# A change to a kernel

A Trainium2 kernel in raw Bass for eight cores. Each change is traced through the code before it is run; then its result is given, and at the end why.

## The inputs

From the reference program:

~~~python
D_MODEL = 1024
BATCH = 8
SEQ = 2048
DEPTH = 2
DEC_BATCH = 128
DEC_SEQ = 1
PAST_LEN = 16384
PAGE_SIZE = 128
D_A = D_MODEL
N_GROUPS_A = 4
CHUNK = 128
D_B = D_MODEL
CONV_W = 3
D_C = D_MODEL
POOL_WINDOWS = (2, 4, 8, 16)
N_GROUPS_C = len(POOL_WINDOWS)
G_C = D_C // N_GROUPS_C
POOL_BUF = max(POOL_WINDOWS) - 1
D_FF = 4 * D_MODEL
N_BRANCH = 3
ALPHA = float((2 * DEPTH) ** 0.25)
BETA = float((8 * DEPTH) ** -0.25)
LN_EPS = 1e-5
IN_SPLITS = (D_A, 2 * D_A, 2 * D_A + D_B, 2 * D_A + 2 * D_B, 2 * D_A + 3 * D_B, 2 * D_A + 3 * D_B + D_C)
D_IN = 2 * D_A + 3 * D_B + D_C + N_BRANCH * D_MODEL
kernel_name = "hybrid_gmlp_conv_pool_decoder_step"
def setup_inputs(seed: int = 0) -> dict:
    key = jax.random.key(seed)
    ks = jax.random.split(key, 24)
    f32 = jnp.float32
    nrm = lambda k, shape, s: (jax.random.normal(k, shape, f32) * s).astype(f32)
    return {
        'x_prompt': nrm(ks[0], (BATCH, SEQ, D_MODEL), 1.0),
        'x_sample': nrm(ks[1], (DEC_BATCH, DEC_SEQ, D_MODEL), 1.0),
        'state_conv': nrm(ks[2], (DEPTH, DEC_BATCH, CONV_W - 1, D_B), 1.0),
        'state_pool': nrm(ks[3], (DEPTH, DEC_BATCH, POOL_BUF, D_C), 1.0),
        'w_in': nrm(ks[4], (DEPTH, D_MODEL, D_IN), D_MODEL ** -0.5),
        'lnv_g': 1.0 + nrm(ks[5], (DEPTH, D_A), 0.02),
        'lnv_b': nrm(ks[6], (DEPTH, D_A), 0.02),
        'w_spatial': nrm(ks[7], (DEPTH, N_GROUPS_A, CHUNK, CHUNK), CHUNK ** -0.5),
        'b_spatial': 1.0 + nrm(ks[8], (DEPTH, N_GROUPS_A, CHUNK), 0.02),
        'w_proj_a': nrm(ks[9], (DEPTH, D_A, D_MODEL), BETA * D_A ** -0.5),
        'conv_w': nrm(ks[10], (DEPTH, CONV_W, D_B), CONV_W ** -0.5),
        'conv_b': nrm(ks[11], (DEPTH, D_B), 0.02),
        'w_proj_b': nrm(ks[12], (DEPTH, D_B, D_MODEL), BETA * D_B ** -0.5),
        'w_pool': nrm(ks[13], (DEPTH, N_GROUPS_C, G_C, G_C), G_C ** -0.5),
        'pool_scale': 0.5 + nrm(ks[14], (DEPTH, D_C), 0.1),
        'w_proj_c': nrm(ks[15], (DEPTH, D_C, D_MODEL), BETA * D_C ** -0.5),
        'w_o': nrm(ks[16], (DEPTH, D_MODEL, D_MODEL), BETA * D_MODEL ** -0.5),
        'ln1_g': 1.0 + nrm(ks[17], (DEPTH, D_MODEL), 0.02),
        'ln1_b': nrm(ks[18], (DEPTH, D_MODEL), 0.02),
        'w_ff1': nrm(ks[19], (DEPTH, D_MODEL, D_FF), D_MODEL ** -0.5),
        'w_ff2': nrm(ks[20], (DEPTH, D_FF, D_MODEL), BETA * D_FF ** -0.5),
        'ln2_g': 1.0 + nrm(ks[21], (DEPTH, D_MODEL), 0.02),
        'ln2_b': nrm(ks[22], (DEPTH, D_MODEL), 0.02),
    }
~~~

## The kernel

This version passes the check below. Parts that the changes do not touch are left out, as marked.

~~~python
import numpy as np
from contextlib import ExitStack
import concourse.bass as bass
import concourse.mybir as mybir
from concourse.bass_utils import run_bass_kernel_spmd
F32 = mybir.dt.float32
BF16 = mybir.dt.bfloat16
AF = mybir.ActivationFunctionType
ALU = mybir.AluOpType
D = 1024
DEPTH = 2
NCORE = 8
SEQ = 2048
NSAMP = 16
NPASS = 2
PT = SEQ // NPASS
# ... lines 17 to 26 stand in the diff
NPV = 7
class Buf:
    __slots__ = ("name", "lw", "rd")
    def __init__(self, name, init=None):
        self.name = name
        self.lw = dict(init) if init else {}
        self.rd = {}
def _merge(dst, src):
# ... lines 35 to 39 left out
class Sched:
# ... lines 41 to 47 left out
    def add(self, eng, emit, reads=(), writes=(), dma=False):
        op = Op()
        op.emit = emit
        op.dma = dma
        raw, other = {}, {}
        for b in reads:
            _merge(raw, b.lw)
        for b in writes:
            _merge(other, b.lw)
            _merge(other, b.rd)
        if dma:
            i = self.dma_n[eng] % self.NDMASEM
            self.dma_n[eng] += 1
            key = ("dma", eng, i)
            n = self.dma_cnt.get(key, 0)
            if n > 0:
                _merge(other, {key: 16 * n})
            self.dma_cnt[key] = n + 1
            tok = (key, 16 * (n + 1))
        else:
            self.cnt[eng] += 1
            tok = (eng, self.cnt[eng])
        op.raw, op.other, op.tok = raw, other, tok
        t = {tok[0]: tok[1]}
        for b in writes:
            b.lw = dict(t)
            b.rd = {}
        for b in reads:
            _merge(b.rd, t)
        self.ops[eng].append(op)
        return tok
# ... lines 79 to 128 left out
def _host_consts():
# ... lines 130 to 133 left out
    bands = np.zeros((128, 12, 128), np.float32)
    for g, w in enumerate(POOL_W):
# ... lines 136 to 139 left out
        bands[:, g * 3 + 0, :] = main
        bands[:, g * 3 + 1, :] = first
        bands[:, g * 3 + 2, :] = halo
    sel = np.zeros((128, 2, 4, SP_), np.float32)
    i8w = np.zeros((128, 4, SP_), np.float32)
    for g, w in enumerate(POOL_W):
        for b in range(SP_):
# ... lines 147 to 150 left out
    return ident, mask, bands, sel, i8w
def build_nc():
    nc = bass.Bass("TRN2", target_bir_lowering=False)
    es = ExitStack()
    def din(name, shape):
        return nc.dram_tensor(name, list(shape), F32, kind="ExternalInput").ap()
    def dout(name, shape):
        return nc.dram_tensor(name, list(shape), F32, kind="ExternalOutput").ap()
# ... lines 159 to 179 left out
    c_sel = din("c_sel", [128, 2 * 4 * SP_])
    c_i8w = din("c_i8w", [128, 4 * SP_])
# ... lines 182 to 190 left out
    def sb(name, shape, dt=F32):
        return es.enter_context(nc.sbuf_tensor(name, list(shape), dt))
# ... lines 193 to 199 left out
    NFT = 6
    ftmp = sb("ftmp", [128, NFT, 512])
    zbuf = sb("zbuf", [128, 3, 514])
    zsb = sb("zsb", [128, 8, SP_, 3])
    xctm = sb("xctm", [128, 4, D], BF16)
    xccar = sb("xccar", [128, D], BF16)
    zcar = sb("zcar", [128, 8, 2])
# ... lines 207 to 212 left out
    bands = sb("bands", [128, 12, 128], BF16)
    selb = sb("selb", [128, 2, 4, SP_], BF16)
    i8wb = sb("i8wb", [128, 4, SP_], BF16)
    WsT = sb("WsT", [128, 4, 128], BF16)
    WsS = sb("WsS", [128, 4, SP_], BF16)
    Bias2 = sb("Bias2", [128, 8, 128])
    Bias2s = sb("Bias2s", [128, 8])
    ws00 = sb("ws00_sb", [128, 4])
    bs0 = sb("bs0_sb", [128, 4])
    zsf = sb("zsf", [128, 8, 128])
    vnT = zsf
# ... lines 224 to 228 left out
    ps = es.enter_context(nc.psum_tensor("ps", [128, 8 * 512], F32))
    S = Sched()
    bank = [Buf(f"bank{i}") for i in range(8)]
# ... lines 232 to 234 left out
    ftb = [Buf(f"ft{i}") for i in range(NFT)]
    zbb = [Buf("zb0"), Buf("zb1"), Buf("zb2")]
    zsbb = Buf("zsb")
    xcb = [Buf(f"xc{i}") for i in range(4)]
    xccb = Buf("xcc")
    zcb = Buf("zc")
# ... lines 241 to 246 left out
    cst = Buf("consts")
    idb = Buf("ident")
    mkb = Buf("mask")
    wsb = Buf("ws00")
    bsb = Buf("bs0")
    cst2 = Buf("consts_pool")
    cst3 = Buf("consts_dve")
    lcst = Buf("layer_consts")
    smallb = [Buf(f"small{i}") for i in range(8)]
# ... lines 256 to 261 stand in the diff
        state["bank"] += 1
        for b in banks:
            bank_age[b] = state["bank"]
        return banks[0]
    def bank1():
        return bank_take([min(range(8), key=lambda b: (bank_age[b], b))])
    def bank2():
        q = min(range(4), key=lambda k: (max(bank_age[2 * k], bank_age[2 * k + 1]), k))
        return bank_take([2 * q, 2 * q + 1])
    def pcols(b, a, n):
        return ps[:, b * 512 + a: b * 512 + a + n]
    def ft_next():
        i = state["ft"] % NFT
        state["ft"] += 1
        return i
    def stg_next():
        i = state["stg"] % 2
        state["stg"] += 1
        return i
    def small_next():
        i = state["small"] % 8
        state["small"] += 1
        return i
    def dma_sp(out, in_, reads=(), writes=()):
        return S.add("sp", lambda e: e.dma_start(out=out, in_=in_), reads, writes, dma=True)
    def dma_pool(out, in_, reads=(), writes=()):
        return S.add("pool", lambda e: e.dma_start(out=out, in_=in_), reads, writes, dma=True)
    def load_unit(src2d, reads=()):
        s = state["slot"] % NSLOT
        state["slot"] += 1
        dma_pool(ring[:, s, :, :], src2d.rearrange("(kc p) n -> p kc n", p=128), reads=reads, writes=[slotb[s]])
        return s
    def load_dunit(src2d):
        if state["slot"] % 2 == 1:
            state["slot"] += 1
        s = state["slot"] % NSLOT
        state["slot"] += 2
# ... lines 299 to 301 left out
    def pe_group(mms, reads, writes):
        def emit(e):
            ins = None
            for (o, l, r, st, sp_) in mms:
                ins = e.matmul(o, l, r, start=st, stop=sp_)
            return ins
        return S.add("pe", emit, reads, writes)
    def pe_transposes(items, reads, writes):
# ... lines 310 to 314 left out
        return S.add("pe", emit, reads, writes)
    def act(out, in_, func, reads, writes, bias=None, scale=None, accum_out=None):
        kw = {}
        if bias is not None:
            kw["bias"] = bias
        if scale is not None:
            kw["scale"] = scale
        if accum_out is not None:
            kw["accum_out"] = accum_out
        return S.add("act", lambda e: e.activation(out=out, in_=in_, func=func, **kw), reads, writes)
    def dve_tt(out, in0, in1, op, reads, writes):
        return S.add("dve", lambda e: e.tensor_tensor(out=out, in0=in0, in1=in1, op=op), reads, writes)
    def dve_ts(out, in0, s1, s2, op0, op1, reads, writes):
        if op1 is None:
            return S.add("dve", lambda e: e.tensor_scalar(out=out, in0=in0, scalar1=s1, scalar2=None, op0=op0),
                         reads, writes)
        return S.add("dve", lambda e: e.tensor_scalar(out=out, in0=in0, scalar1=s1, scalar2=s2, op0=op0, op1=op1),
                     reads, writes)
    def dve_stt(out, in0, scalar, in1, op0, op1, reads, writes, accum_out=None):
        if accum_out is not None:
            return S.add("dve", lambda e: e.scalar_tensor_tensor(out=out, in0=in0, scalar=scalar, in1=in1,
                                                                 op0=op0, op1=op1, accum_out=accum_out),
                         reads, writes)
        return S.add("dve", lambda e: e.scalar_tensor_tensor(out=out, in0=in0, scalar=scalar, in1=in1,
                                                             op0=op0, op1=op1), reads, writes)
    def dve_copy(out, in_, reads, writes):
        return S.add("dve", lambda e: e.tensor_copy(out=out, in_=in_), reads, writes)
    def pv(l, v, c):
        i = (l * NPV + v) * 8 + c
        return pvec[:, i:i + 1]
    dma_sp(ident[:, :], c_ident, writes=[idb])
    def load_pool_consts():
        dma_pool(bands[:, :, :], c_bands.rearrange("p (a b) -> p a b", a=12), writes=[cst2])
        dma_pool(selb[:, :, :, :], c_sel.rearrange("p (h a b) -> p h a b", h=2, a=4), writes=[cst2])
        dma_pool(i8wb[:, :, :], c_i8w.rearrange("p (a b) -> p a b", a=4), writes=[cst2])
    S.add("dve", lambda e: e.memset(ones[:, :], 1.0), (), [cst3])
    S.add("dve", lambda e: e.memset(epsb[:, :], LN_EPS), (), [cst3])
    S.add("dve", lambda e: e.memset(zsf[:, :, :], 0.0), (), [zsfb])
    dve_copy(identb[:, :], ident[:, :], [idb], [cst3])
    def passthrough_copies(after):
        for l_ in range(DEPTH):
            dma_sp(ncs[l_, :, 0, :], sconv[l_, :, 1, :], reads=after)
            for h in range(2):
                dma_sp(nps[l_, h * 8:(h + 1) * 8, 0:14, :], spool[l_, h * 8:(h + 1) * 8, 1:15, :])
    def out_dma(out, in_, reads):
        dma_sp(out, in_, reads=reads)
# ... lines 361 to 367 stand in the diff
        c0 = i * 128
        b = bank1()
        pt = bank_bf(b)
        pe_transposes([(pt[:, c * 128:(c + 1) * 128], src_ap[:, c * 128:(c + 1) * 128], identb[:, :])
                       for c in range(8)], [src_b, cst3], [bank[b]])
        act(T[:, :, c0:c0 + 128], pt.rearrange("p (c t) -> p c t", c=8), AF.Copy, [bank[b]], [Tb[i]])
    def xstat_project(i, slots, dst_reads, lhs_of_kc):
        b = bank2()
        mms = []
        for h in range(2):
            for kc in range(8):
                mms.append((ps[:, (b + h) * 512:(b + h + 1) * 512],
# ... lines 380 to 383 left out
        pe_group(mms, dst_reads + sl, [bank[b], bank[b + 1]])
# ... lines 385 to 391 left out
    class LayerNorm:
# ... lines 393 to 399 left out
        def squares(self, i):
            k, sb_ = self.st[i][0:2]
            xi = state["xc"] % 4
            state["xc"] += 1
            self.st[i][2] = xi
            act(xctm[:, xi, :], R[:, i, :], AF.Square, [Rb[i]], [xcb[xi], sb_], accum_out=stat[:, k, 1:2])
        def center(self, i):
            k, sb_ = self.st[i][0:2]
            sj = stg_next()
            self.st[i][3] = sj
            dve_ts(sm[:, k, 2:3], stat[:, k, 0:1], -1.0 / D, None, ALU.mult, None, [sb_], [mnb[k]])
            dve_ts(mv[:, k, 1:2], stat[:, k, 0:1], sm[:, k, 2:3], float(D) * LN_EPS, ALU.mult, ALU.add,
                   [sb_, mnb[k]], [mnb[k]])
            dve_stt(stage[:, sj, :], R[:, i, :], sm[:, k, 2:3], lnbc[:, self.gi, :], ALU.add, ALU.mult,
                    [Rb[i], mnb[k], lnbv[self.gi]], [stg[sj]])
        def root(self, i):
            k, sb_ = self.st[i][0:2]
            act(sm[:, k, 0:1], stat[:, k, 1:2], AF.Sqrt, [sb_, mnb[k]], [sb_], bias=mv[:, k, 1:2], scale=1.0)
        def scale(self, i):
            k, sb_, _xi, sj = self.st[i]
            S.add("dve", lambda e: e.reciprocal(out=sm[:, k, 1:2], in_=sm[:, k, 0:1]), [sb_], [sb_])
            dve_stt(R[:, i, :], stage[:, sj, :], sm[:, k, 1:2], lnbc[:, self.gi + 1, :], ALU.mult, ALU.add,
                    [stg[sj], sb_, lnbv[self.gi + 1]], [Rb[i]])
        def half(self, i):
            xi = self.st[i][2]
            act(xctm[:, xi, :], R[:, i, :], AF.Copy, [Rb[i]], [xcb[xi]])
        def to_T(self, i):
            xi = self.st[i][2]
            transpose_bf(i, xctm[:, xi, :], xcb[xi])
    def merge_branch(l, br, hbufs, wproj, first, Mb_new, wrd=()):
        hv = B2[:, :].rearrange("p (c t) -> p c t", c=8)
# ... lines 431 to 433 left out
        def g_stage(k):
            jp, jj, w, t0, n = items[k]
# ... lines 436 to 440 left out
            pe_group([(pcols(bg_, 0, n), ring[:, sg, kc, jj * 128:(jj + 1) * 128], T[:, kc, t0:t0 + n],
                       kc == 0, kc == 7) for kc in range(8)],
                     [slotb[sg]] + [Tb[i] for i in wt_tiles(w)], [bank[bg_]])
            f = ft_next()
            act(ftmp[:, f, 0:n], pcols(bg_, 0, n), AF.Sigmoid, [bank[bg_]], [ftb[f]])
            items[k] = (jp, jj, w, t0, n, f)
        def p_stage(k):
            jp, jj, w, t0, n, f = items[k]
# ... lines 449 to 451 left out
            pe_group([(pcols(bp, 0, n), ring[:, sp_, kc, jj * 128:(jj + 1) * 128], hv[:, kc, t0:t0 + n],
# ... lines 453 to 455 left out
            if first:
                dve_tt(mg[:, j, t0:t0 + n], ftmp[:, f, 0:n], pcols(bp, 0, n), ALU.mult,
                       [ftb[f], bank[bp]], [mb])
            else:
                f2 = ft_next()
                dve_tt(ftmp[:, f2, 0:n], ftmp[:, f, 0:n], pcols(bp, 0, n), ALU.mult,
                       [ftb[f], bank[bp]], [ftb[f2]])
                dve_tt(mg[:, j, t0:t0 + n], mg[:, j, t0:t0 + n], ftmp[:, f2, 0:n], ALU.add,
                       [ftb[f2], mb], [mb])
        for jp in range(4):
            for jj in range(2):
                for w, (t0, n) in enumerate(cur["WT"]):
                    items.append((jp, jj, w, t0, n))
        run_pipeline(len(items), [g_stage, p_stage], [0, 2])
    class LayerConsts:
# ... lines 471 to 479 left out
        def masks(self):
            si = self.si
            st3 = stage[:, si, 0:512].rearrange("p (g t) -> p g t", g=4)
            for g in range(4):
                dve_tt(st3[:, g, :], st3[:, g, :], maskt[:, :], ALU.mult, [stg[si], mkb], [stg[si]])
            dve_copy(WsT[:, :, :], st3, [stg[si]], [lcst])
            for g in range(4):
                dve_ts(WsS[:, g, :], ident[:, 0:SP_], ws00[:, g:g + 1], None, ALU.mult, None,
                       [idb, wsb], [lcst])
        def sums(self):
            si, si2, l2 = self.si, self.si2, self.l2
            br_ = bank1()
            pe_group([(pcols(br_, 0, 512), ones[:, :], stage[:, si, 0:512], True, True)],
                     [stg[si], cst3], [bank[br_]])
            bs3 = stage[:, si2, 0:512].rearrange("p (g t) -> p g t", g=4)
            for c in range(8):
                g = c // 2
                dve_stt(Bias2[:, c, :], pcols(br_, g * 128, 128), pv(l2, PV_LNVB, c), bs3[:, g, :],
                        ALU.mult, ALU.add, [bank[br_], stg[si2], cst], [lcst])
                dve_stt(Bias2s[:, c:c + 1], ws00[:, g:g + 1], pv(l2, PV_LNVB, c), bs0[:, g:g + 1],
                        ALU.mult, ALU.add, [wsb, bsb, cst], [lcst])
        def conv_load(self):
            self.si3 = stg_next()
            dma_sp(stage[0:2 * SP_, self.si3, :],
                   sconv[self.l2, 0:SP_, :, :].rearrange("b k d -> (b k) d"), writes=[stg[self.si3]])
        def conv_state(self):
            si = self.si3
            bz = bank2()
            pe_transposes([(pcols(bz, c * 128, 128), stage[:, si, c * 128:(c + 1) * 128], ident[:, :])
                           for c in range(8)], [stg[si], idb], [bank[bz], bank[bz + 1]])
# ... lines 510 to 516 stand in the diff
    hv = B2[:, :].rearrange("p (c t) -> p c t", c=8)
    xb = B2[:, :].rearrange("p (i d) -> p i d", i=9)
    mg = B1[:, 0:8 * NTOK].rearrange("p (c t) -> p c t", c=8)
    av = mg
    xh = B1[:, :].rearrange("p (i d) -> p i d", i=9)
    def x_rows(l, p, i):
        if l == 0:
            return x_p[p * PT + i * 128: p * PT + (i + 1) * 128, :], ()
        return hx[p, i * 128:(i + 1) * 128, :], [hxb[p][i]]
    def load_R(l, p, i, after=()):
        src, rd = x_rows(l, p, i)
        dma_sp(R[:, i, :], src, reads=list(rd) + list(after), writes=[Rb[i]])
    steps = [(l, p) for l in range(DEPTH) for p in range(NPASS)]
    S.add("dve", lambda e: e.memset(R[:, 8, :], 0.0), (), [Rb[8]])
    XB = [Buf(f"xb{i}") for i in range(9)]
    B2all = XB
    S.add("dve", lambda e: e.memset(xb[:, 8, :], 0.0), (), [XB[8]])
    def first_x(i):
        if i < NT128:
            dma_pool(xb[:, i, :], x_p[i * 128:(i + 1) * 128, :], writes=[XB[i]])
        else:
            dma_pool(xb[0:SP_, 8, :], x_s[0:SP_, :], writes=[XB[8]])
    first_x(0)
    lc0 = LayerConsts(0)
    for kstep, (l, p) in enumerate(steps):
# ... lines 542 to 548 stand in the diff
        B1all = XH
        slots = []
        for h in range(2):
            slots.append(load_dunit(w_in[l, :, C_V + h * 512: C_V + (h + 1) * 512]))
            if kstep == 0:
                for i in ((1, 2), (3, 4, 5, 6, 7, 8))[h]:
                    first_x(i)
        stA = {}
        def a1_half(i, h, b, slots=slots):
            c0 = i * 128
            pe_group([(ps[:, (b + h) * 512:(b + h + 1) * 512], T[:, kc, c0:c0 + 128], slots[h][1][:, kc, :],
                       kc == 0, kc == 7) for kc in range(8)],
                     [Tb[i], slotb[slots[h][0]], slotb[slots[h][0] + 1]], [bank[b + h]])
        def a1_proj(i, b=None):
            if b is None:
# ... lines 564 to 571 left out
            a0, a1 = ps[:, b * 512:(b + 1) * 512], ps[:, (b + 1) * 512:(b + 2) * 512]
            S.add("dve", lambda e: e.bn_stats(out=stat[:, k, 0:6], in_=a0), [bank[b]], [sbuf_])
            S.add("dve", lambda e: e.bn_stats(out=stat[:, k, 6:12], in_=a1), [bank[b + 1]], [sbuf_])
            S.add("dve", lambda e: e.bn_aggr(out=mv[:, k, :], in_=stat[:, k, :]), [sbuf_], [sbuf_])
            act(sm[:, k, 0:1], mv[:, k, 1:2], AF.Sqrt, [sbuf_, cst3], [sbuf_], bias=epsb[:, :], scale=1.0)
        def a1_norm(i):
            b, k, sbuf_ = stA[i]
            S.add("dve", lambda e: e.reciprocal(out=sm[:, k, 1:2], in_=sm[:, k, 0:1]), [sbuf_], [sbuf_])
            dve_stt(sm[:, k, 2:3], mv[:, k, 0:1], -1.0, sm[:, k, 1:2], ALU.mult, ALU.mult, [sbuf_], [sbuf_])
            act(xh[:, i, :], ps[:, b * 512:(b + 2) * 512], AF.Identity,
                [bank[b], bank[b + 1], sbuf_], [XH[i]], bias=sm[:, k, 2:3], scale=sm[:, k, 1:2])
            if i == 8:
                sx = stg_next()
                stA["xhs"] = sx
                act(stage[:, sx, :], ps[:, b * 512:(b + 2) * 512], AF.Identity,
                    [bank[b], bank[b + 1], sbuf_], [stg[sx]], bias=sm[:, k, 2:3], scale=sm[:, k, 1:2])
        if kstep == 0:
# ... lines 589 to 591 left out
                early[i] = bank2()
                bank_age[early[i]] = bank_age[early[i] + 1] = 1 << 30
                a1_half(i, 0, early[i])
            dma_sp(maskt[:, :], c_mask, reads=[XB[2]], writes=[mkb])
            dma_sp(pvec[:, :], pvec_d, writes=[cst])
            lc0.loads()
            transpose_bf(3, xb[:, 3, :], XB[3])
            for i in range(9):
# ... lines 600 to 614 stand in the diff
        def sample_rows():
            bt = bank2()
            sx = stA["xhs"]
            pe_transposes([(pcols(bt, c * 128, 128), stage[:, sx, c * 128:(c + 1) * 128], ident[:, :])
                           for c in range(8)], [stg[sx], idb], [bank[bt], bank[bt + 1]])
            for c in range(8):
                act(vnT[:, c, 0:SP_], pcols(bt, c * 128, SP_), AF.Identity, [bank[bt], bank[bt + 1], cst], [vnb],
                    bias=pv(l, PV_LNVB, c), scale=pv(l, PV_LNVG, c))
        def sample_rows_out():
            bt2 = bank2()
            pe_transposes([(ps[:, bt2 * 512 + c * 128: bt2 * 512 + (c + 1) * 128], vnT[:, c, :], ident[:, :])
                           for c in range(8)], [vnb, idb], [bank[bt2], bank[bt2 + 1]])
            si = stg_next()
            act(stage[0:SP_, si, :], ps[0:SP_, bt2 * 512:(bt2 + 2) * 512], AF.Copy,
                [bank[bt2], bank[bt2 + 1]], [stg[si]])
            out_dma(cvs[l, 0:SP_, :], stage[0:SP_, si, :], [stg[si]])
        dB2 = Sched.retag(B2all)
        HA = {(c, w): Buf(f"ha{c}_{w}", dB2) for c in range(8) for w in range(3)}
        B2all = list(HA.values())
        for cp in range(4):
            if kstep == 0 and cp == 1:
                lc0.conv_state()
            if has_s and cp == 1:
                sample_rows()
            if has_s and cp == 2:
                sample_rows_out()
            su = load_unit(w_in[l, :, C_U + cp * 256: C_U + (cp + 1) * 256])
            for cc in range(2):
                c = cp * 2 + cc
                g = c // 2
                for w, (t0, n) in enumerate(cur["WT"]):
                    bu = bank1()
                    pe_group([(pcols(bu, 0, n), ring[:, su, kc, cc * 128:(cc + 1) * 128], T[:, kc, t0:t0 + n],
                               kc == 0, kc == 7) for kc in range(8)],
# ... lines 649 to 668 stand in the diff
        def pool_loads():
            fold["st"] = []
            for h in range(2):
                si = stg_next()
                dma_sp(stage[:, si, :].rearrange("p (a k) -> p a k", a=4),
                       w_poolT[l, h * 4:(h + 1) * 4, :, :].rearrange("a p k -> p a k"), writes=[stg[si]])
                fold["st"].append(si)
            for m in range(8):
                si = fold["st"][m // 4]
                dve_ts(wpT[:, m, :], stage[:, si, (m % 4) * 256:(m % 4 + 1) * 256], pv(l, PV_PS, m), None,
                       ALU.mult, None, [stg[si], cst], [wptb])
        def pool_fold(halves):
            for h in halves:
# ... lines 682 to 684 left out
                for m in range(8):
                    g, kk = m // 2, m % 2
                    b = bank1()
                    pe_group([(pcols(b, 0, 512), wpT[:, g * 2 + dd, kk * 128:(kk + 1) * 128], wc[1][:, g * 2 + dd, :],
                               dd == 0, dd == 1) for dd in range(2)],
                             [wptb, slotb[wc[0]], slotb[wc[0] + 1]], [bank[b]])
                    if m % 2 == 0:
                        act(view[:, m, :], pcols(b, 0, 512), AF.Copy, [bank[b]], [vb[m]])
                    else:
                        dve_copy(view[:, m, :], pcols(b, 0, 512), [bank[b]], [vb[m]])
# ... lines 695 to 698 left out
        B1all = list(MG.values())
        if new_layer:
            new_layer.loads()
        if p == 0:
            pool_loads()
        merge_branch(l, 0, HA, w_pa, True, MG)
        if p == 0:
            pool_fold([0])
# ... lines 707 to 721 stand in the diff
            if p == 0 and cp == 2:
                pool_fold([1])
            if new_layer and cp == 2:
                new_layer.sums()
                new_layer.conv_load()
            scg = load_unit(w_in[l, :, C_CG + cp * 256: C_CG + (cp + 1) * 256])
            sxb = load_unit(w_in[l, :, C_XB + cp * 256: C_XB + (cp + 1) * 256])
            sbg = load_unit(w_in[l, :, C_BG + cp * 256: C_BG + (cp + 1) * 256])
            for cc in range(2):
                c = cp * 2 + cc
                prev_z = None
                for w, (t0, n) in enumerate(cur["WT"]):
                    trd = [Tb[i] for i in wt_tiles(w)]
                    bks = []
                    for su_ in (scg, sxb, sbg):
                        bb = bank1()
                        pe_group([(pcols(bb, 0, n), ring[:, su_, kc, cc * 128:(cc + 1) * 128],
                                   T[:, kc, t0:t0 + n], kc == 0, kc == 7) for kc in range(8)],
                                 [slotb[su_]] + trd, [bank[bb]])
                        bks.append(bb)
# ... lines 742 to 771 stand in the diff
                        if kstep == 0:
                            load_R(0, 0, c, [HB[(c, w)]])
                            if c == 7:
                                dma_sp(R[0:SP_, 8, :], x_s[0:SP_, :], writes=[Rb[8]])
        def conv_rows_out():
            bt = bank2()
            pe_transposes([(ps[:, bt * 512 + c * 128: bt * 512 + (c + 1) * 128], zsf[:, c, :], ident[:, :])
                           for c in range(8)], [zsfb, idb], [bank[bt], bank[bt + 1]])
            si = stg_next()
            act(stage[0:SP_ + 2, si, :], ps[0:SP_ + 2, bt * 512:(bt + 2) * 512], AF.Copy,
                [bank[bt], bank[bt + 1]], [stg[si]])
            if has_s:
                out_dma(ncs[l, 0:SP_, 1, :], stage[0:SP_, si, :], [stg[si]])
            if p == NPASS - 1:
                out_dma(ncp[l, :, :], stage[SP_:SP_ + 2, si, :], [stg[si]])
        merge_branch(l, 1, HB, w_pb, False, MG)
        dB2 = Sched.retag(B2all)
        HC = {(c, w): Buf(f"hc{c}_{w}", dB2) for c in range(8) for w in range(3)}
        B2all = list(HC.values())
        slots = [load_dunit(w_in[l, :, C_XC + h * 512: C_XC + (h + 1) * 512]) for h in range(2)]
        spp, ppv = None, None
        if has_s:
            spp = state["slot"] % NSLOT
            state["slot"] += 1
# ... lines 796 to 800 left out
        def c_proj(i, slots=slots):
# ... lines 802 to 807 left out
            if i == NT128 - 1:
                cur_ap, cur_b = xccar[:, :], xccb
            else:
                xi = state["xc"] % 4
                state["xc"] += 1
                cur_ap, cur_b = xctm[:, xi, :], xcb[xi]
            if i == 0:
                prev = (xccar[:, :], xccb) if p > 0 else None
            else:
                prev = stC[i - 1][0:2]
            stC[i] = (cur_ap, cur_b, prev)
            act(cur_ap, ps[:, b * 512:(b + 2) * 512], AF.Copy, [bank[b], bank[b + 1]], [cur_b])
            if (i == NT128 - 1 and p == NPASS - 1) or i == 8:
                si = stg_next()
                act(stage[:, si, :], ps[:, b * 512:(b + 2) * 512], AF.Copy, [bank[b], bank[b + 1]], [stg[si]])
                if i == 8:
                    out_dma(nps[l, 0:SP_, 14, :], stage[0:SP_, si, :], [stg[si]])
                else:
                    out_dma(npp[l, :, :], stage[113:128, si, :], [stg[si]])
        def c_pool(i, spp=spp, ppv=ppv):
            c0, n = tile_cols(i)
            cur_ap, cur_b, prev = stC[i]
            bd = bank2()
            mms = []
            rd = [cur_b, cst2]
            first_tile = (i == 0 and p == 0)
            for cc in range(8):
                g = cc // 2
                o = ps[:, bd * 512 + cc * 128: bd * 512 + cc * 128 + n]
                if i < NT128:
                    kind = 1 if first_tile else 0
# ... lines 839 to 845 stand in the diff
                    mms.append((o, ppv[:, 1, cc * 128:(cc + 1) * 128], selb[:, 1, g, :], False, False))
                    mms.append((o, cur_ap[:, cc * 128:(cc + 1) * 128], i8wb[:, g, :], False, True))
            if i < NT128 and not first_tile:
                rd.append(prev[1])
# ... lines 850 to 856 stand in the diff
        merge_branch(l, 2, HC, w_pp, False, MG, [wppb[l]])
# ... lines 858 to 866 stand in the diff
            ln1.squares(i)
        f1 = {}
        def f1_unit(gq, jp):
# ... lines 870 to 876 stand in the diff
            bb = bank1()
            pe_group([(pcols(bb, 0, n), ring[:, s1, kc, jj * 128:(jj + 1) * 128], T[:, kc, t0:t0 + n],
                       kc == 0, kc == 7) for kc in range(8)],
# ... lines 880 to 917 stand in the diff
                ff1_group(0, j, w, AG)
        if nxt:
            nl, np_ = nxt
            nNTI = 9 if np_ == 0 else 8
        for gq in range(4):
            if gq > 0:
                dF = Sched.retag(B1all)
                AG = {(j, w): Buf(f"ag{gq}_{j}_{w}", dF) for j in range(8) for w in range(3)}
                B1all = list(AG.values())
                for j in range(8):
                    for w in range(len(cur["WT"])):
                        ff1_group(gq, j, w, AG)
            slots = [load_dunit(w_f2[l, gq * 1024:(gq + 1) * 1024, h * 512:(h + 1) * 512]) for h in range(2)]
            if gq == 0 and kstep == 0:
                passthrough_copies([AG[(0, 0)]])
            if gq == 1 and nxt:
                dB2 = Sched.retag(B2all)
                XB = [Buf(f"xb{i}", dB2) for i in range(9)]
                B2all = XB
                for i in range(nNTI):
                    src, rd = x_rows(nl, np_, i)
                    dma_pool(xb[:, i, :], src, reads=rd, writes=[XB[i]])
# ... lines 940 to 946 stand in the diff
                            ALU.mult, ALU.add, [Rb[i], bank[b], bank[b + 1]], [Rb[i]])
                elif gq < 3:
                    dve_tt(R[:, i, :], R[:, i, :], ps[:, b * 512:(b + 2) * 512], ALU.add,
                           [Rb[i], bank[b], bank[b + 1]], [Rb[i]])
                else:
                    acc, accb = ln2.small(i)
                    dve_stt(R[:, i, :], ps[:, b * 512:(b + 2) * 512], 1.0, R[:, i, :], ALU.mult, ALU.add,
                            [Rb[i], bank[b], bank[b + 1]], [Rb[i], accb], accum_out=acc)
                    ln2.squares(i)
            def store(i):
                if l < DEPTH - 1:
                    dma_sp(hx[p, i * 128:(i + 1) * 128, :], R[:, i, :], reads=[Rb[i]], writes=[hxb[p][i]])
                elif i < NT128:
                    out_dma(y_p[p * PT + i * 128: p * PT + (i + 1) * 128, :], R[:, i, :], [Rb[i]])
                else:
                    out_dma(y_s[0:SP_, :], R[0:SP_, 8, :], [Rb[8]])
                if nxt and i < nNTI:
                    load_R(nl, np_, i)
            if gq < 3:
                for i in range(NTI):
                    ff2(i)
            else:
                for t in range(max(NTI, nNTI if nxt else 0) + 1):
                    if t < NTI:
                        ff2(t)
                    if 1 <= t <= NTI:
                        ln2.scale(t - 1)
                        store(t - 1)
                    if t < NTI:
                        ln2.center(t)
                        ln2.root(t)
                    if nxt and t < nNTI:
                        transpose_bf(t, xb[:, t, :], XB[t])
                if nxt and nNTI > NTI:
# ... lines 981 to 988 left out
    for k, n in S.dma_cnt.items():
# ... lines 990 to 992 left out
    S.emit_all(nc, block, sems, final_waits)
# ... lines 994 to 1000 left out
def kernel(x_prompt, x_sample, state_conv, state_pool, w_in, lnv_g, lnv_b, w_spatial, b_spatial,
# ... lines 1002 to 1016 left out
    ident, mask, bands, sel, i8w = _host_consts()
    shared = {
# ... lines 1019 to 1021 left out
        "c_ident": ident, "c_mask": mask, "c_bands": np.ascontiguousarray(bands.reshape(128, 12 * 128)),
        "c_sel": np.ascontiguousarray(sel.reshape(128, 2 * 4 * SP_)),
        "c_i8w": np.ascontiguousarray(i8w.reshape(128, 4 * SP_)),
    }
    in_maps = []
    for c in range(NCORE):
# ... lines 1028 to 1032 left out
        in_maps.append(m)
    nc = _get_nc()
    res = run_bass_kernel_spmd(nc, in_maps, core_ids=list(range(NCORE)))
# ... lines 1036 to 1045 left out
~~~

## The check

Each version is built for the chip and then run in the instruction-level simulator with its race detector on. The run must end, and the outputs must be finite and agree with the reference within bounds. A version can fail by a data race, a semaphore race, a deadlock, NaN or inf, wrong values, a read of memory that it has not written, or a refusal by the build. The simulator fills memory that was never written with NaN and refuses most reads of bytes that still belong to an earlier tile. The race detector takes semaphore waits and drains, with what follows from them, as order. Queue order serves between TensorE's matmuls and transposes, except in the row-tile case below; on another engine it does not order a compute instruction's write after an earlier compute instruction's read, whatever the distance. It also counts as data races, when nothing orders them, two engines on one PSUM bank and 32-partition quadrant, reads included; two matmuls from different row tiles of one tiling mode into one bank and quadrant; and two Pool instructions in which different Q7 cores both read or both write the same 16 partitions, the cores being counted from each operand's start partition. A wait on an engine's compute instruction covers its earlier compute instructions. Most reads of SBUF or PSUM bytes last written under another tensor's name are refused, padding included.

## Change 1, to the kernel above

~~~diff
--- before.py
+++ after.py
@@ -17,10 +17,12 @@
 SP_ = NSAMP
 NTOK = PT + 128
 NT128 = PT // 128
-WT = [(0, 512), (512, 512), (PT, SP_)]
+WT_S = [(0, 384), (384, 384), (768, 256 + SP_)]
+WT_P = [(0, 512), (512, 512)]
 ALPHA = float((2 * DEPTH) ** 0.25)
 LN_EPS = 1e-5
 POOL_W = (2, 4, 8, 16)
+HALO = 16
 NSLOT = 10
 C_U, C_V, C_BG, C_CG, C_XB, C_XC, C_GATE = 0, 1024, 2048, 3072, 4096, 5120, 6144
 PV_LNVG, PV_LNVB, PV_CW0, PV_CW1, PV_CW2, PV_CB, PV_PS = range(7)
@@ -256,6 +258,7 @@
     mnb = [Buf(f"mean{i}") for i in range(8)]
     zsfb = Buf("zsf")
     vnb = zsfb
+    cur = {"NTI": 9, "WT": WT_S}
     state = {"bank": 0, "slot": 0, "ft": 0, "stg": 0, "small": 0, "zb": 0, "xc": 0, "dt": 0}
     bank_age = [0] * 8
     def bank_take(banks):
@@ -361,7 +364,11 @@
     def tile_cols(i):
         return (i * 128, 128) if i < NT128 else (PT, SP_)
     def wt_tiles(w):
-        return list(range(4 * w, 4 * w + 4)) if w < 2 else [8]
+        if cur["NTI"] == 9:
+            return list(range(3 * w, 3 * w + 3))
+        return list(range(4 * w, 4 * w + 4))
+    def w_of(i):
+        return i // 3 if cur["NTI"] == 9 else i // 4
     def bank_bf(b):
         return ps[:, b * 512:(b + 1) * 512].bitcast(BF16)
     def transpose_bf(i, src_ap, src_b):
@@ -510,7 +517,6 @@
             for c in range(8):
                 dve_copy(zsb[:, c, :, 0:2], pcols(bz, c * 128, 2 * SP_).rearrange("p (b k) -> p b k", k=2),
                          [bank[bz], bank[bz + 1]], [zsbb])
-    cur = {"NTI": 9, "WT": WT}
     fold = {}
     B1all = [Buf("B1init")]
     B2all = [Buf("B2init")]
@@ -542,7 +548,7 @@
         nxt = steps[kstep + 1] if kstep + 1 < len(steps) else None
         has_s = (p == 0)
         NTI = 9 if has_s else 8
-        cur["NTI"], cur["WT"] = NTI, (WT if has_s else WT[:2])
+        cur["NTI"], cur["WT"] = NTI, (WT_S if has_s else WT_P)
         new_layer = LayerConsts(l + 1) if (p == NPASS - 1 and l + 1 < DEPTH) else None
         dA = Sched.retag(B1all)
         XH = [Buf(f"xh{i}", dA) for i in range(9)]
@@ -600,15 +606,13 @@
                 if 5 <= i + 2 < 9:
                     transpose_bf(i + 2, xb[:, i + 2, :], XB[i + 2])
                 a1_proj(i, early.get(i))
+                a1_norm(i)
                 if i == 2:
                     transpose_bf(4, xb[:, 4, :], XB[4])
-                if i > 0:
-                    a1_norm(i - 1)
                 if i == 6:
                     lc0.masks()
                 if i == 7:
                     lc0.sums()
-            a1_norm(8)
             lc0.conv_load()
         else:
             run_pipeline(NTI, [a1_proj, a1_norm], [0, 1])
@@ -649,20 +653,22 @@
                              [slotb[su]] + [Tb[i] for i in wt_tiles(w)], [bank[bu]])
                     bs_ = bank1()
                     f = ft_next()
-                    if w < 2:
-                        pe_group([(pcols(bs_, j * 128, 128), xh[:, 4 * w + j, c * 128:(c + 1) * 128],
-                                   WsT[:, g, :], True, True) for j in range(4)],
-                                 [XH[4 * w + j] for j in range(4)] + [lcst], [bank[bs_]])
-                        dve_stt(ftmp[:, f, :].rearrange("p (j t) -> p j t", j=4),
-                                pcols(bs_, 0, 512).rearrange("p (j t) -> p j t", j=4),
-                                pv(l, PV_LNVG, c),
-                                Bias2[:, c:c + 1, :].to_broadcast([128, 4, 128]),
-                                ALU.mult, ALU.add, [bank[bs_], lcst, cst], [ftb[f]])
-                    else:
-                        pe_group([(pcols(bs_, 0, SP_), xh[:, 8, c * 128:(c + 1) * 128],
-                                   WsS[:, g, :], True, True)], [XH[8], lcst], [bank[bs_]])
-                        dve_stt(ftmp[:, f, 0:SP_], pcols(bs_, 0, SP_), pv(l, PV_LNVG, c),
-                                Bias2s[:, c:c + 1].to_broadcast([128, SP_]),
+                    tl = wt_tiles(w)
+                    np128 = len([i for i in tl if i < 8])
+                    mms = [(pcols(bs_, (i - tl[0]) * 128, 128), xh[:, i, c * 128:(c + 1) * 128], WsT[:, g, :],
+                            True, True) for i in tl if i < 8]
+                    if 8 in tl:
+                        mms.append((pcols(bs_, np128 * 128, SP_), xh[:, 8, c * 128:(c + 1) * 128], WsS[:, g, :],
+                                    True, True))
+                    pe_group(mms, [XH[i] for i in tl] + [lcst], [bank[bs_]])
+                    dve_stt(ftmp[:, f, 0:np128 * 128].rearrange("p (j t) -> p j t", j=np128),
+                            pcols(bs_, 0, np128 * 128).rearrange("p (j t) -> p j t", j=np128),
+                            pv(l, PV_LNVG, c),
+                            Bias2[:, c:c + 1, :].to_broadcast([128, np128, 128]),
+                            ALU.mult, ALU.add, [bank[bs_], lcst, cst], [ftb[f]])
+                    if 8 in tl:
+                        dve_stt(ftmp[:, f, np128 * 128:np128 * 128 + SP_], pcols(bs_, np128 * 128, SP_),
+                                pv(l, PV_LNVG, c), Bias2s[:, c:c + 1].to_broadcast([128, SP_]),
                                 ALU.mult, ALU.add, [bank[bs_], lcst, cst], [ftb[f]])
                     dve_tt(hv[:, c, t0:t0 + n], ftmp[:, f, 0:n], pcols(bu, 0, n), ALU.mult,
                            [ftb[f], bank[bu]], [HA[(c, w)]])
@@ -707,15 +713,15 @@
         dB2 = Sched.retag(B2all)
         HB = {(c, w): Buf(f"hb{c}_{w}", dB2) for c in range(8) for w in range(3)}
         B2all = list(HB.values())
-        def b_conv(item):
-            (c, w, t0, n, zsrc, zb_, f, bbg) = item
-            fa = ftmp[:, f, 0:n]
-            act(fa, zsrc(0), AF.Identity, [zb_, cst], [ftb[f]], bias=pv(l, PV_CB, c), scale=pv(l, PV_CW0, c))
-            for k3 in (1, 2):
-                dve_stt(fa, zsrc(k3), pv(l, PV_CW0 + k3, c), fa, ALU.mult, ALU.add, [zb_, ftb[f], cst], [ftb[f]])
-            dve_tt(hv[:, c, t0:t0 + n], fa, pcols(bbg, 0, n), ALU.mult, [ftb[f], bank[bbg]], [HB[(c, w)]])
-        if kstep == 0:
-            load_pool_consts()
+        def b_conv(c, w, t0, n, parts, f, bbg):
+            for (a0, m, zsrc, zb_) in parts:
+                fa = ftmp[:, f, a0:a0 + m]
+                act(fa, zsrc(0), AF.Identity, [zb_, cst], [ftb[f]], bias=pv(l, PV_CB, c), scale=pv(l, PV_CW0, c))
+                for k3 in (1, 2):
+                    dve_stt(fa, zsrc(k3), pv(l, PV_CW0 + k3, c), fa, ALU.mult, ALU.add,
+                            [zb_, ftb[f], cst], [ftb[f]])
+            dve_tt(hv[:, c, t0:t0 + n], ftmp[:, f, 0:n], pcols(bbg, 0, n), ALU.mult,
+                   [ftb[f], bank[bbg]], [HB[(c, w)]])
         for cp in range(4):
             if new_layer and cp == 1:
                 new_layer.masks()
@@ -742,30 +748,31 @@
                     bcg, bxb, bbg = bks
                     f = ft_next()
                     act(ftmp[:, f, 0:n], pcols(bcg, 0, n), AF.Copy, [bank[bcg]], [ftb[f]])
-                    if w < 2:
-                        zi = state["zb"] % 3
-                        state["zb"] += 1
-                        dve_tt(zbuf[:, zi, 2:2 + n], ftmp[:, f, 0:n], pcols(bxb, 0, n), ALU.mult,
-                               [ftb[f], bank[bxb]], [zbb[zi]])
-                        if w == 0:
-                            if p == 0:
-                                S.add("dve", lambda e, zi=zi: e.memset(zbuf[:, zi, 0:2], 0.0), (), [zbb[zi]])
-                            else:
-                                dve_copy(zbuf[:, zi, 0:2], zcar[:, c, :], [zcb], [zbb[zi]])
+                    m = min(n, PT - t0)
+                    zi = state["zb"] % 3
+                    state["zb"] += 1
+                    dve_tt(zbuf[:, zi, 2:2 + m], ftmp[:, f, 0:m], pcols(bxb, 0, m), ALU.mult,
+                           [ftb[f], bank[bxb]], [zbb[zi]])
+                    if w > 0:
+                        zp, mp = prev_z
+                        dve_copy(zbuf[:, zi, 0:2], zbuf[:, zp, mp:mp + 2], [zbb[zp]], [zbb[zi]])
+                    elif p == 0:
+                        S.add("dve", lambda e, zi=zi: e.memset(zbuf[:, zi, 0:2], 0.0), (), [zbb[zi]])
+                    else:
+                        dve_copy(zbuf[:, zi, 0:2], zcar[:, c, :], [zcb], [zbb[zi]])
+                    if t0 + m == PT:
+                        if p == 0:
+                            dve_copy(zcar[:, c, :], zbuf[:, zi, m:m + 2], [zbb[zi]], [zcb])
                         else:
-                            dve_copy(zbuf[:, zi, 0:2], zbuf[:, prev_z, 512:514], [zbb[prev_z]], [zbb[zi]])
-                            if p == 0:
-                                dve_copy(zcar[:, c, :], zbuf[:, zi, 512:514], [zbb[zi]], [zcb])
-                            else:
-                                dve_copy(zsf[:, c, SP_:SP_ + 2], zbuf[:, zi, 512:514], [zbb[zi]], [zsfb])
-                        prev_z = zi
-                        item = (c, w, t0, n, (lambda k3, zi=zi, n=n: zbuf[:, zi, k3:k3 + n]), zbb[zi], f, bbg)
-                    else:
-                        dve_tt(zsb[:, c, :, 2], ftmp[:, f, 0:n], pcols(bxb, 0, n), ALU.mult,
+                            dve_copy(zsf[:, c, SP_:SP_ + 2], zbuf[:, zi, m:m + 2], [zbb[zi]], [zsfb])
+                    prev_z = (zi, m)
+                    parts = [(0, m, (lambda k3, zi=zi, m=m: zbuf[:, zi, k3:k3 + m]), zbb[zi])]
+                    if m < n:
+                        dve_tt(zsb[:, c, :, 2], ftmp[:, f, m:n], pcols(bxb, m, n - m), ALU.mult,
                                [ftb[f], bank[bxb]], [zsbb])
                         dve_copy(zsf[:, c, 0:SP_], zsb[:, c, :, 2], [zsbb], [zsfb])
-                        item = (c, w, t0, n, (lambda k3, c=c: zsb[:, c, :, k3]), zsbb, f, bbg)
-                    b_conv(item)
+                        parts.append((m, SP_, (lambda k3, c=c: zsb[:, c, :, k3]), zsbb))
+                    b_conv(c, w, t0, n, parts, f, bbg)
                     if p == 0 and w == 0:
                         if c < 4:
                             dma_sp(lnbc[:, c, :], lnbc_d[l, c, :, :], reads=[HB[(c, w)]], writes=[lnbv[c]])
@@ -839,7 +846,8 @@
                     mms.append((o, cur_ap[:, cc * 128:(cc + 1) * 128], bands[:, g * 3 + kind, :],
                                 True, first_tile))
                     if not first_tile:
-                        mms.append((o, prev[0][:, cc * 128:(cc + 1) * 128], bands[:, g * 3 + 2, :],
+                        mms.append((ps[:, bd * 512 + cc * 128: bd * 512 + cc * 128 + HALO],
+                                    prev[0][:, cc * 128:(cc + 1) * 128], bands[:, g * 3 + 2, 0:HALO],
                                     False, True))
                 else:
                     mms.append((o, ppv[:, 0, cc * 128:(cc + 1) * 128], selb[:, 0, g, :], True, False))
@@ -850,7 +858,7 @@
             if i == 8:
                 rd.append(slotb[spp])
             pe_group(mms, rd, [bank[bd], bank[bd + 1]])
-            w = i // 4 if i < NT128 else 2
+            w = w_of(i)
             act(hv[:, :, c0:c0 + n], ps[:, bd * 512:(bd + 2) * 512].rearrange("p (c t) -> p c t", c=8)[:, :, 0:n],
                 AF.Copy, [bank[bd], bank[bd + 1]], [HC[(cc, w)] for cc in range(8)])
         run_pipeline(NTI, [c_proj, c_pool], [0, 1])
@@ -858,9 +866,13 @@
         wslots = [load_dunit(w_o[l, :, h * 512:(h + 1) * 512]) for h in range(2)]
         ln1 = LayerNorm(0)
         def wo(i):
+            wo_sum(i, wo_mm(i))
+        def wo_mm(i):
             c0, n = tile_cols(i)
-            w = i // 4 if i < NT128 else 2
+            w = w_of(i)
             b = xstat_project(i, wslots, [MG[(j, w)] for j in range(8)], lambda kc, c0=c0: mg[:, kc, c0:c0 + 128])
+            return b
+        def wo_sum(i, b):
             acc, accb = ln1.small(i)
             dve_stt(R[:, i, :], R[:, i, :], ALPHA, ps[:, b * 512:(b + 2) * 512],
                     ALU.mult, ALU.add, [Rb[i], bank[b], bank[b + 1]], [Rb[i], accb], accum_out=acc)
@@ -870,7 +882,7 @@
             if (gq, jp) not in f1:
                 f1[(gq, jp)] = load_unit(w_f1[l, :, gq * 1024 + jp * 256: gq * 1024 + (jp + 1) * 256])
             return f1[(gq, jp)]
-        def ff1_group(gq, j, w, AG):
+        def ff1_group(gq, j, w, AG, later=None):
             t0, n = cur["WT"][w]
             s1 = f1_unit(gq, j // 2)
             jj = j % 2
@@ -880,38 +892,53 @@
                      [slotb[s1]] + [Tb[i] for i in wt_tiles(w)], [bank[bb]])
             f = ft_next()
             act(ftmp[:, f, 0:n], pcols(bb, 0, n), AF.Relu, [bank[bb]], [ftb[f]])
-            dve_tt(av[:, j, t0:t0 + n], ftmp[:, f, 0:n], pcols(bb, 0, n), ALU.mult,
-                   [ftb[f], bank[bb]], [AG[(j, w)]])
+            def product():
+                dve_tt(av[:, j, t0:t0 + n], ftmp[:, f, 0:n], pcols(bb, 0, n), ALU.mult,
+                       [ftb[f], bank[bb]], [AG[(j, w)]])
+            if later is None:
+                product()
+            else:
+                later.append(product)
         if p == 0:
             for v in (0, 2):
                 dve_ts(lnbc[:, v, :], lnbc[:, v, :], float(D) ** 0.5, None, ALU.mult, None, [lnbv[v]], [lnbv[v]])
         last = NTI - 1
-        for t in range(NTI):
+        for t in range(last):
             wo(t)
             if t >= 1:
                 ln1.scale(t - 1)
                 ln1.half(t - 1)
             if t >= 3:
                 ln1.to_T(t - 3)
-            if t < last:
-                ln1.center(t)
-                ln1.root(t)
+            ln1.center(t)
+            ln1.root(t)
+        bl = wo_mm(last)
+        ln1.to_T(last - 3)
         dF = Sched.retag(B1all)
         AG = {(j, w): Buf(f"ag0_{j}_{w}", dF) for j in range(8) for w in range(3)}
         B1all = list(AG.values())
-        ff1_group(0, 0, 0, AG)
+        later = []
+        ff1_group(0, 0, 0, AG, later)
+        ff1_group(0, 1, 0, AG, later)
+        ln1.to_T(last - 2)
+        wo_sum(last, bl)
+        ln1.scale(last - 1)
+        ln1.half(last - 1)
         ln1.center(last)
         ln1.root(last)
-        ln1.to_T(last - 2)
-        ff1_group(0, 1, 0, AG)
+        later.pop(0)()
+        ff1_group(0, 2, 0, AG, later)
+        ln1.to_T(last - 1)
         ln1.scale(last)
+        ff1_group(0, 3, 0, AG, later)
         ln1.half(last)
-        ff1_group(0, 2, 0, AG)
-        ln1.to_T(last - 1)
-        ff1_group(0, 3, 0, AG)
-        ff1_group(0, 4, 0, AG)
+        for f1p in later:
+            f1p()
+        n1 = 7 if has_s else 6
+        for j in range(4, n1):
+            ff1_group(0, j, 0, AG)
         ln1.to_T(last)
-        for j in range(5, 8):
+        for j in range(n1, 8):
             ff1_group(0, j, 0, AG)
         for w in range(1, len(cur["WT"])):
             for j in range(8):
@@ -940,7 +967,7 @@
             ln2 = LayerNorm(2)
             def ff2(i, slots=slots, AG=AG, gq=gq, ln2=ln2):
                 c0, n = tile_cols(i)
-                w = i // 4 if i < NT128 else 2
+                w = w_of(i)
                 b = xstat_project(i, slots, [AG[(j, w)] for j in range(8)], lambda kc, c0=c0: av[:, kc, c0:c0 + 128])
                 if gq == 0:
                     dve_stt(R[:, i, :], R[:, i, :], ALPHA, ps[:, b * 512:(b + 2) * 512],
~~~

### Trace

1. Hunks in order.
   - Constants: `WT` becomes `WT_S` and `WT_P`; `HALO = 16` is new.
   - `cur` is defined earlier.
   - `wt_tiles` and `w_of` map windows to tiles.
   - In kstep 0, `a1_norm(i)` follows `a1_proj(i)` directly.
   - Branch A: windows of mixed tiles, one bank `bs_`, up to 272 columns.
   - Branch B: `b_conv` takes `parts`, and `if kstep == 0: load_pool_consts()` disappears. `zbuf`, `zsb`, `zcar` and `zsf` are indexed by `m`.
   - Pool: the halo matmul narrows to 16 columns; `w_of` picks the buffers.
   - `wo` splits into `wo_mm` and `wo_sum`; `ff1_group` may defer its product; the LN1 tail is reordered.
   - `ff2` uses `w_of`.

2. Windows. With `NTI` 9: (0,384) holds tiles 0-2, (384,384) tiles 3-5, (768,272) tiles 6, 7 and 8, ending at column 1040 of 1152. `w_of(8)` is 2. With `NTI` 8: 512-column windows, tiles 0-3 and 4-7. The maps agree with the columns. The largest `n` is 512, within one bank and within `ftmp`.

3. kstep 0, A1. Does the earlier `a1_norm(8)` take a stage slot still in use? `lc0.loads()` precedes the loop, `masks()` runs at i=6 and `sums()` at i=7. The i=8 norm comes after both, so its `stg_next()` follows their reads, and `conv_load` comes after that, as before. `a1_norm(i)` reads bank b immediately after its statistics, so no later `bank2()` can take it first. The `early` banks are read sooner than before.

4. Branch A, window 2: `tl` = [6,7,8], `np128` = 2. Matmuls fill columns 0-127, 128-255 and 256-271 of one bank. Each is a single start/stop matmul. A later start clears written bits and no data, as the Trainium skill's PSUM page states, and nothing accumulates there. The two `dve_stt` cover 0-255 and 256-271, then `dve_tt` reads 0-271. In window 0 `np128` is 3 and `Bias2` broadcasts over 3. Every column read has a writer.

5. Branch B, p=0. Window 0: m=384, zbuf columns 2-385 written, 0-1 memset. Window 1 copies `zbuf[:, zp, 384:386]`, the last two values. Window 2: n=272, m = min(272, 256) = 256; t0+m = 1024 = PT, so `zcar` takes columns 256:258. The sample part multiplies 16 columns from 256 before `b_conv` overwrites `ftmp`. With three zbuf slots the previous one survives. In p=1, window 1 has m=512 and `zsf` gets 512:514. The values match the convolution.

6. Removed block in the same hunk: who writes `bands`, `selb` and `i8wb` now? The only printed writers are the three `dma_pool` calls inside `def load_pool_consts()`, each with `writes=[cst2]`. The only printed call was under `if kstep == 0:` just after `b_conv`, and it is deleted. The new text goes from the last line of `b_conv` straight to `for cp in range(4):`. No other hunk adds a call. The omitted ranges are unchanged by the edit; a second call there would have been redundant before, and none is shown.

7. Consequence. At kstep 0, `c_pool(0)` has `first_tile` true and kind 1, so for cc=0 it issues `cur_ap[...]` against `bands[:, 1, :]`, start and stop both True. `rd = [cur_b, cst2]`, but `cst2` has an empty `lw`, so no wait is made and no refusal comes from `Buf`. `bands` is its own SBUF tensor that nothing has written, so it holds the simulator's NaN fill. The product is NaN in all 128 columns of the PSUM slice. The `act` Copy puts it into `hv` with `HC[(cc, 0)]`; `merge_branch(l, 2, HC, w_pp, ...)` adds it into `mg`, and `wo` carries it into R and `y_p`. Tile 8 likewise uses unwritten `selb` and `i8wb`. With no writer there are no two accesses to race, and no wait lacks its increment.

8. Halo matmul. The largest window is 16, so an output column needs the previous tile only for columns 0-14; 16 columns suffice. The main matmul sets the written bits of all 128 columns immediately before, so the narrow one adds in 0-15 and leaves the rest. The arithmetic is right once `bands` holds data.

9. Deferred products. Can a bank be retaken before its product is recorded? Takes after `bl` (two banks) are to_T, g0, g1, to_T, g2, to_T: six other banks. g0's product is recorded before g2. g3 then takes the least recently used bank, one of `bl`, which `wo_sum` has already read. g1, g2 and g3 keep theirs. Of six `ftmp` slots four are used. `av` overlays `mg`, but `wo_mm(last)` records its reads before `retag`, so the products wait for it.

10. LN1 tail, last=8. `to_T(5)` precedes the first `ff1_group` of window 0, which needs tiles 0-2; with last=7 `to_T(4)` has run and tiles 0-3 are ready. `squares(last)` takes the xctm slot of last-4, whose `to_T` ran at t = last-1. `scale(last-1)` reads its stage slot before `center(last)` takes the other. `to_T(last)` precedes windows 1 and up. This order holds.

11. Weighing. The reshaped windows, the halo and the deferred products close by the lines above. The deleted call leaves three constant tensors unwritten on every schedule, met first at `c_pool(0)`. It could be named an unwritten read, but since the simulator fills such memory with NaN, the forecast is that it shows as NaN out of the pool matmul and on toward the outputs.

Verdict before the run: it produces NaN or inf (chance of passing: 3 in 100).

### Result

The version read memory that it had not written, or went out of bounds.

~~~text
RuntimeError: Attempt to read data for sbuf tensor bands (id: 25) accessed memory that's uninitialized
~~~

## Trying a fix

Step 6 found this fault: the deleted `load_pool_consts()` call. The message's sbuf tensor `bands` (id 25) is the one step 7 follows, but its read is refused rather than passed on as NaN. The original place suffices, because `cst2` then has writers before the first `c_pool`.

~~~diff
--- before.py
+++ after.py
@@ -723,4 +723,6 @@
             dve_tt(hv[:, c, t0:t0 + n], ftmp[:, f, 0:n], pcols(bbg, 0, n), ALU.mult,
                    [ftb[f], bank[bbg]], [HB[(c, w)]])
+        if kstep == 0:
+            load_pool_consts()
         for cp in range(4):
             if new_layer and cp == 1:
~~~

The three loads fill `bands`, `selb` and `i8wb` once, and each pool matmul group waits for them through `cst2`. No ring slot, stage slot or bank is taken. The remaining risk is a fault that the refusal hid: the narrowed halo matmul, the deferred products and the reordered LN1 tail come after the failing read. Their bank and slot counts close in the trace, so a pass is likely. Chance of passing: 88 in 100.

The patched version passed the check.

The pass confirms that the two restored lines cure the fault: the three tensors are loaded before the pool matmuls read them. The rest of the change stands, and only its deletion of the call is taken back. No run tested the other hunks one by one, and the patched version was not run on a chip. By the code, the call could also stand beside `lc0.loads()`, earlier in that step; that was not run.

## Why change 1 failed

Rule, from the check's text: a version fails by a read of memory that it has not written. Before the change the call under `if kstep == 0:` met it, by loading the constants ahead of the first `c_pool`. A chip would be harmed too: by the code, the pool constants would be whatever SBUF held, so nothing would make the pooled branch and the outputs computed from it right. Not run.

The trace in hindsight. The trace found the cause but not the outcome: it expected NaN, and the run refused the read. Step 6 decided the case by finding the deleted call.

Step 7 is false in "The product is NaN in all 128 columns of the PSUM slice": the read was refused, so no product was formed. Step 11 repeats it with "the forecast is that it shows as NaN out of the pool matmul".

Step 1 is false in "`zbuf`, `zsb`, `zcar` and `zsf` are indexed by `m`": only `zbuf` is, while the indices of the other three hold no `m`. Its "up to 272 columns" fits only the window that holds tile 8; the other windows of branch A take 384 or 512 columns of `bs_`. Neither point touches the cause.

The recounted numbers hold: 768 + 272 = 1040, 768 + 256 = 1024, and halo columns 0 to 14. Step 6 left open a second call in omitted ranges; the refusal settles that none had filled the tensor before the read. Step 3 leans on the left-out body of `loads()`.

To carry over. When an edit deletes or replaces lines, check that each tensor still has a writer ahead of its first reader, one-time loads of constants included; with this code's `Buf` tracking, a missing writer adds no wait and raises no error.
